# Reordering of the seven-product output projection: weight pieces, PSUM use order, operand sums and their signals across PE, ACT and DVE

A Trainium2 kernel in raw Bass, reviewed for correctness before it was run.

## The reference

~~~python
import jax, jax.numpy as jnp
from jax import lax
import numpy as np
D_MODEL = 1024
BATCH = 1
SEQ = 2048
DEPTH = 1
MEM_LEN = 256
N_MIXERS = 2
CHUNK = 64
NORM_EPS = 1e-6
GLA_HEADS = 4
GLA_DK = (D_MODEL // 2) // GLA_HEADS
GLA_DV = D_MODEL // GLA_HEADS
GLA_GATE_RANK = 16
GLA_TAU = 16.0
HGRN_EXPAND = 128
HGRN_HEADS = D_MODEL // HGRN_EXPAND
HGRN_DF = HGRN_EXPAND
HGRN_FDIM = HGRN_HEADS * HGRN_DF
HGRN_DI = D_MODEL // HGRN_HEADS
XA_HEADS = 4
XA_DH = 128
XA_DIM = XA_HEADS * XA_DH
MLP_HIDDEN = 4 * D_MODEL
MIX_OUT_DIM = D_MODEL + XA_DIM
GLA_SPLITS = (GLA_HEADS * GLA_DK, GLA_HEADS * GLA_DK, GLA_HEADS * GLA_DV, GLA_GATE_RANK, D_MODEL, XA_DIM)
HGRN_SPLITS = (HGRN_FDIM, HGRN_FDIM, D_MODEL, D_MODEL, XA_DIM)
GLA_IN_DIM = sum(GLA_SPLITS)
HGRN_IN_DIM = sum(HGRN_SPLITS)
kernel_name = "hybrid_gla_hgrn2_memxattn_sqrelu"
def rms_norm(x, gain):
    x32 = x.astype(jnp.float32)
    y = x32 * lax.rsqrt(jnp.mean(x32 * x32, axis=-1, keepdims=True) + NORM_EPS)
    return (y * gain.astype(jnp.float32)).astype(x.dtype)
def split_cols(a, sizes):
    idx = [int(v) for v in np.cumsum(sizes)[:-1]]
    return jnp.split(a, idx, axis=-1)
def chunked_gated_linear_attention(q, k, v, log_decay):
    B, T, H, dk = q.shape
    dv = v.shape[-1]
    n = T // CHUNK
    def to_chunks(a):
        return a.astype(jnp.float32).reshape(B, n, CHUNK, H, a.shape[-1]).transpose(1, 0, 3, 2, 4)
    causal = jnp.tril(jnp.ones((CHUNK, CHUNK), dtype=bool))[None, None, :, :, None]
    def step(S, inp):
        qb, kb, vb, gb = inp
        b = jnp.cumsum(gb, axis=2)
        rel = jnp.exp(jnp.where(causal, b[:, :, :, None, :] - b[:, :, None, :, :], -jnp.inf))
        attn = jnp.einsum('bhtd,bhsd,bhtsd->bhts', qb, kb, rel)
        o = (jnp.einsum('bhtd,bhdv->bhtv', qb * jnp.exp(b), S)
             + jnp.einsum('bhts,bhsv->bhtv', attn, vb))
        b_last = b[:, :, -1, :]
        S = (jnp.exp(b_last)[..., None] * S
             + jnp.einsum('bhsd,bhsv->bhdv', kb * jnp.exp(b_last[:, :, None, :] - b), vb))
        return S, o
    S0 = jnp.zeros((B, H, dk, dv), jnp.float32)
    _, o = lax.scan(step, S0, (to_chunks(q), to_chunks(k), to_chunks(v), to_chunks(log_decay)))
    return o.transpose(1, 0, 3, 2, 4).reshape(B, T, H, dv)
def gla_branch(h, w_in, w_gate2, b_gate, out_gain):
    B, T, _ = h.shape
    q, k, v, g_lr, r, xq = split_cols(h @ w_in, GLA_SPLITS)
    q = q.reshape(B, T, GLA_HEADS, GLA_DK) * (GLA_DK ** -0.5)
    k = k.reshape(B, T, GLA_HEADS, GLA_DK)
    v = v.reshape(B, T, GLA_HEADS, GLA_DV)
    z = (g_lr @ w_gate2 + b_gate).astype(jnp.float32)
    log_alpha = (jax.nn.log_sigmoid(z) / GLA_TAU).reshape(B, T, GLA_HEADS, GLA_DK)
    o = chunked_gated_linear_attention(q, k, v, log_alpha)
    o = rms_norm(o, out_gain) * jax.nn.silu(r.astype(jnp.float32)).reshape(B, T, GLA_HEADS, GLA_DV)
    return o.reshape(B, T, D_MODEL).astype(h.dtype), xq
def hgrn2_branch(h, w_in, lower_bound, out_gain):
    B, T, _ = h.shape
    q, f, i, g, xq = split_cols(h @ w_in, HGRN_SPLITS)
    q = jax.nn.silu(q).reshape(B, T, HGRN_HEADS, HGRN_DF) * (HGRN_DF ** -0.5)
    lb = lower_bound.astype(jnp.float32)
    forget = lb + (1.0 - lb) * jax.nn.sigmoid(f.astype(jnp.float32))
    k = (1.0 - forget).reshape(B, T, HGRN_HEADS, HGRN_DF)
    log_f = jnp.log(forget).reshape(B, T, HGRN_HEADS, HGRN_DF)
    i = i.reshape(B, T, HGRN_HEADS, HGRN_DI)
    o = chunked_gated_linear_attention(q, k, i, log_f)
    o = rms_norm(o, out_gain) * jax.nn.silu(g.astype(jnp.float32)).reshape(B, T, HGRN_HEADS, HGRN_DI)
    return o.reshape(B, T, D_MODEL).astype(h.dtype), xq
def memory_cross_attention(xq, m, w_kv):
    B, T, _ = xq.shape
    km, vm = split_cols(m @ w_kv, (XA_DIM, XA_DIM))
    qh = xq.reshape(B, T, XA_HEADS, XA_DH)
    km = km.reshape(B, -1, XA_HEADS, XA_DH)
    vm = vm.reshape(B, -1, XA_HEADS, XA_DH)
    scores = jnp.einsum('bthd,bmhd->bhtm', qh, km).astype(jnp.float32) * (XA_DH ** -0.5)
    p = jax.nn.softmax(scores, axis=-1).astype(vm.dtype)
    out = jnp.einsum('bhtm,bmhd->bthd', p, vm)
    return out.reshape(B, T, XA_DIM)
def sq_relu_mlp(h, w_up, w_down):
    u = jax.nn.relu(h @ w_up)
    return (u * u) @ w_down
def setup_inputs(seed: int = 0) -> dict:
    key = jax.random.key(seed)
    ks = jax.random.split(key, 20)
    n_gla = len(range(0, DEPTH, N_MIXERS))
    n_hgrn = len(range(1, DEPTH, N_MIXERS))
    f32 = jnp.float32
    def w(k, shape, fan_in):
        return jax.random.normal(k, shape, f32) * (fan_in ** -0.5)
    def gain(k, shape):
        return 1.0 + 0.02 * jax.random.normal(k, shape, f32)
    return {
        "x": jax.random.normal(ks[0], (BATCH, SEQ, D_MODEL), f32),
        "mem": jax.random.normal(ks[1], (BATCH, MEM_LEN, D_MODEL), f32),
        "norm_mix": gain(ks[2], (DEPTH, D_MODEL)),
        "norm_mem": gain(ks[3], (DEPTH, D_MODEL)),
        "w_kv": w(ks[4], (DEPTH, D_MODEL, 2 * XA_DIM), D_MODEL),
        "w_out": w(ks[5], (DEPTH, MIX_OUT_DIM, D_MODEL), MIX_OUT_DIM),
        "norm_mlp": gain(ks[6], (DEPTH, D_MODEL)),
        "w_up": w(ks[7], (DEPTH, D_MODEL, MLP_HIDDEN), D_MODEL),
        "w_down": w(ks[8], (DEPTH, MLP_HIDDEN, D_MODEL), MLP_HIDDEN),
        "gla_w_in": w(ks[9], (n_gla, D_MODEL, GLA_IN_DIM), D_MODEL),
        "gla_w_gate2": w(ks[10], (n_gla, GLA_GATE_RANK, GLA_HEADS * GLA_DK), GLA_GATE_RANK),
        "gla_b_gate": 0.1 * jax.random.normal(ks[11], (n_gla, GLA_HEADS * GLA_DK), f32),
        "gla_out_gain": gain(ks[12], (n_gla, GLA_DV)),
        "hgrn_w_in": w(ks[13], (n_hgrn, D_MODEL, HGRN_IN_DIM), D_MODEL),
        "hgrn_lower_bounds": 0.1 * jax.random.normal(ks[14], (DEPTH, HGRN_FDIM), f32),
        "hgrn_out_gain": gain(ks[15], (n_hgrn, HGRN_DI)),
        "final_norm": gain(ks[16], (D_MODEL,)),
    }
def reference(x, mem, norm_mix, norm_mem, w_kv, w_out, norm_mlp, w_up, w_down,
              gla_w_in, gla_w_gate2, gla_b_gate, gla_out_gain,
              hgrn_w_in, hgrn_lower_bounds, hgrn_out_gain, final_norm):
    p = jax.nn.softmax(hgrn_lower_bounds.astype(jnp.float32), axis=0)
    lower_bounds = jnp.cumsum(p, axis=0) - p[0]
    for i in range(DEPTH):
        j = i // N_MIXERS
        h = rms_norm(x, norm_mix[i])
        m = rms_norm(mem, norm_mem[i])
        if i % N_MIXERS == 0:
            y_mix, xq = gla_branch(h, gla_w_in[j], gla_w_gate2[j], gla_b_gate[j], gla_out_gain[j])
        else:
            y_mix, xq = hgrn2_branch(h, hgrn_w_in[j], lower_bounds[i], hgrn_out_gain[j])
        y_mem = memory_cross_attention(xq, m, w_kv[i])
        x = x + jnp.concatenate([y_mix, y_mem.astype(y_mix.dtype)], axis=-1) @ w_out[i]
        x = x + sq_relu_mlp(rms_norm(x, norm_mlp[i]), w_up[i], w_down[i])
    return rms_norm(x, final_norm)
_drawn_inputs = setup_inputs
def setup_inputs(seed=0):
    import zlib
    import numpy as np
    out = dict(_drawn_inputs(seed))
    spreads = {}
    factors = {'norm_mix': 2.81,
     'norm_mem': 8.0,
     'norm_mlp': 9.997,
     'gla_out_gain': 18.874,
     'final_norm': 8.103}
    for name, (base, spread) in spreads.items():
        noise = np.random.default_rng([zlib.crc32(name.encode()), seed]).standard_normal(out[name].shape)
        drawn = base * np.exp(spread * noise) if base else spread * noise
        out[name] = __import__('jax').numpy.asarray(drawn.astype(out[name].dtype))
    for name, factor in factors.items():
        out[name] = (out[name] * factor).astype(out[name].dtype)
    return out
~~~

## The kernel before

This version deadlocked:

~~~text
DeadlockException: Deadlock detected!
simulate(): machine quiescent with 47 timeline(s) still parked — deadlock:
  core 0 I-15387: parked on DeviceAcquire { device: Engine { engine: PE, component: WAIT_STAGE }, role: OTHER, parts: DeviceParts { mask: 65535, mode: 0 } }
  core 0 I-15387: parked on SemWait { wait: SyncWait { sync_type: semaphore, id: 110, ant_name: Some("bank_read2"), wait_mode: sem_ge_imm, wait_value: Some(51), wait_reg: None }, receive_overhead_ns: 29 }
  core 0 I-15388: parked on DeviceAcquire { device: Engine { engine: PE, component: WAIT_STAGE }, role: OTHER, parts: DeviceParts { mask: 65535, mode: 0 } }
  core 0 I-15389: parked on DeviceAcquire { device: Engine { engine: PE, component: WAIT_STAGE }, role: OTHER, parts: DeviceParts { mask: 65535, mode: 0 } }
  core 0 I-15390: parked on DeviceAcquire { device: Engine { engine: PE, component: WAIT_STAGE }, role: OTHER, parts: DeviceParts { mask: 65535, mode: 0 } }
  core 0 I-15391: parked on DeviceAcquire { device: Engine { engine: PE, component: WAIT_STAGE }, role: OTHER, parts: DeviceParts { mask: 65535, mode: 0 } }
  core 0 I-15392: parked on DeviceAcquire { device: Engine { engine: PE, component: WAIT_STAGE }, role: OTHER, parts: DeviceParts { mask: 65535, mode: 0 } }
  core 0 I-15394: parked on DeviceAcquire { device: Engine { engine: PE, component: WAIT_STAGE }, role: OTHER, parts: DeviceParts { mask: 65535, mode: 0 } }
[cut]
~~~

Parts that the change does not touch are left out, as marked.

~~~python
from contextlib import ExitStack
import numpy as np
import concourse.bass as bass
from concourse import mybir
F32 = mybir.dt.float32
F32R = mybir.dt.float32r
BF16 = mybir.dt.bfloat16
U8 = mybir.dt.uint8
ALU = mybir.AluOpType
ACT = mybir.ActivationFunctionType
AX_X = mybir.AxisListType.X
P = 128
D = 1024
KD = D // P
SEQ = 2048
BLOCK = 512
BLOCKS = SEQ // BLOCK
TILES = BLOCK // P
MEM = 256
MT = MEM // P
HEADS = 4
DK = 128
DV = 256
RANK = 16
PAIR = 2 * RANK
TAU = 16.0
XH = 4
XD = XH * P
HIDDEN = 4 * D
EPS = 1e-6
QSCALE = DK ** -0.5
XSCALE = P ** -0.5
COL_Q = 0
COL_K = COL_Q + HEADS * DK
COL_V = COL_K + HEADS * DK
COL_G = COL_V + HEADS * DV
COL_R = COL_G + RANK
COL_XQ = COL_R + D
SPANS = [32, 8, 2]
RUNGS = len(SPANS) + 1
NEAR = 0
KINDS = [(1, 3, 0), (2, 2, 96), (3, 1, 160)]
COLS = 192
ODD = P // 2
LINE = 512
QUERY_DECAY = RUNGS - 1
KEY_DECAY = QUERY_DECAY + 1
DECAYS = KEY_DECAY + 1
CHUNK = 2048
FCOLS = CHUNK // KD
KG = 4
C_XQ, C_Q, C_K, C_V, C_R = 0, 2, 4, 6, 10
C_OUT = C_R + 4
OUT_ORDER = (2, 0, 1)
KV_CHUNKS = 4
UPS = HIDDEN // FCOLS
GROUPS = 4
DEPTH = UPS // GROUPS
NEXT_X = 15
RING = DEPTH + 1
HALF = BLOCK // 2
OPERANDS = 7
A11, A12, A22, S1, S2, S3, S4 = range(OPERANDS)
B11, B21, B22, T1, T3, T4, T2 = range(7)
PRODUCTS = [("M1", A11, B11, 2, True, (0, 0)), ("M5", S1, T1, 4, True, (1, 1)), ("M6", S2, T2, 2, False, (0, 1)),
            ("M3", S4, B22, 4, False, (0, 1)), ("M7", S3, T3, 2, False, (1, 1)), ("M2", A12, B21, 6, True, (0, 0)),
            ("M4", A22, T4, 2, False, (1, 0))]
OUT_PIECES = [[("M1", "m", 0)], [("M5", "m", 0)], [("M1", "y", 0), ("M1", "y", 2)], [("M2", "m", 0), ("M2", "y", 0)],
              [("M2", "y", 2), ("M5", "y", 0)], [("M5", "y", 2), ("M6", "m", 0)], [("M6", "y", 0), ("M6", "y", 2)],
              [("M7", "m", 0), ("M7", "y", 0)], [("M7", "y", 2), ("M3", "m", 0)], [("M3", "y", 0), ("M3", "y", 2)],
              [("M4", "m", 0), ("M4", "y", 0)], [("M4", "y", 2)]]
OUT_BANKS = {"M1": 2, "M6": 2, "M7": 2, "M4": 2, "M5": 4, "M3": 4, "M2": 6}
OPERANDS_OF = {name: (a, b, quarter) for name, a, b, _, _, quarter in PRODUCTS}
ORDERED = {"M2": "M1", "M3": "M6", "M7": "M5"}
Y_PLACE = {S4: 0, S3: 1, S1: 2, S2: 3}
MEM_PLACE = {S1: 0, S2: 1, S3: 2, S4: 3}
Y_LOWS = [(0, 0), (1, 0), (0, 1), (1, 1), (2, 1), (3, 1)]
MLP = []
for _g in range(GROUPS):
    _first = 0 if _g == 0 else DEPTH * _g + 1
    MLP += [("up", c) for c in range(_first, min(DEPTH * (_g + 1) + 1, UPS))]
    MLP += [("down", _g, j) for j in range(len(PRODUCTS))]
LAST_UP = MLP.index(("up", UPS - 1))
PIECES = 2
MIX_STEPS = UPS
OUT_MIX = 6
NEXT_X_TILES = {3: (0, 1), 4: (2, 3), 5: (4, 5), 6: (6, 7)}
MIX_EARLY = 6
MIX_IN_OUT = 8
STEPS = 2 * (C_OUT - C_V)
# ... lines 91 to 118 left out
def block_uses(plain):
# ... lines 120 to 155 left out
    if plain:
        yield from plain_output_uses()
    else:
        yield from output_uses()
    for what in MLP:
        if what[0] == "up":
# ... lines 162 to 178 left out
        yield 4 + g, ("hT", 1, g)
def output_uses():
    def products(*names):
        for name in names:
            for pair in range(2):
                yield OUT_BANKS[name] + pair, ("out", name, pair)
    def transposed(*tiles):
        for c, p in tiles:
            yield (c if c < 2 else p), ("oT", c, p)
    yield from products("M1")
    yield from transposed((0, 0), (1, 0))
    yield from products("M5")
    yield from state_uses("o", 3, False)
    yield from transposed((0, 1), (1, 1), (2, 0), (2, 1), (3, 0), (3, 1))
    yield from state_uses("kT", 3, False)
    yield from products("M2")
    yield from state_uses("su", 3, False)
    yield from products("M6", "M7", "M3", "M4")
    for g in range(KD // 2):
        yield (6, 7, 4, 5)[g], ("hT", 0, g)
    for g in range(KD // 2):
        yield (2, 3, 6, 7)[g], ("hT", 1, g)
def attention_uses(i):
    for p in range(2):
        yield 2 + p, ("score", i - C_Q, p)
    if i > C_Q:
        for p in range(2):
            yield 6 + p, ("pT", i - C_Q - 1, p)
def state_uses(what, c, plain):
    last = c == TILES - 1
    if what == "kT":
        yield 0 if last else 2, ("kT", c)
    elif what == "su":
        for p in range(2):
            yield ((6 if plain else 0) + p if last else 3 - p), ("su", c, p)
# ... lines 214 to 218 left out
STATE_STEPS = {8: [("kT", 0)], 9: [("su", 0), ("o", 0)], 10: [("kT", 1)], 11: [("su", 1), ("o", 1)],
               12: [("kT", 2)], 13: [("su", 2), ("o", 2)]}
EARLY = UseOrder(early_uses())
# ... lines 222 to 226 left out
FIRST, OTHERS = Layout(6, True), Layout(len(OUT_PIECES), False)
def layout(n):
    return OTHERS if n else FIRST
def build(nc, x, mem, norm_mix, norm_mem, w_kv, w_out, norm_mlp, w_up, w_down, w_in, w_gate2, b_gate,
          out_gain, final_norm, rung_masks, identity, scan_mask, x_columns, mem_columns, w_mix, w_out_mix, out):
    with ExitStack() as ctx:
        def sb(name, shape, dt=F32):
            return ctx.enter_context(nc.sbuf_tensor(name, shape, dt))
        def sem(name):
            return ctx.enter_context(nc.semaphore(name))
        sb("first_line", [P, LINE // 4 - 32])
        h_hi = sb("h_hi", [P, KD, BLOCK], F32R)
        with ExitStack() as low:
            h_lo = low.enter_context(nc.sbuf_tensor("h_lo", [P, KD, BLOCK], F32R))
# ... lines 241 to 272 left out
        with ExitStack() as mixers:
            def mx(name, shape, dt=F32):
                return mixers.enter_context(nc.sbuf_tensor(name, shape, dt))
# ... lines 276 to 288 left out
            with ExitStack() as low:
                mem_lo = low.enter_context(nc.sbuf_tensor("mem_lo", [P, XH, BLOCK], F32R))
# ... lines 291 to 293 left out
        with ExitStack() as mlp:
            u_hi = mlp.enter_context(nc.sbuf_tensor("u_hi", [P, RING, OPERANDS, HALF], F32R))
            u_lo = mlp.enter_context(nc.sbuf_tensor("u_lo", [P, RING, OPERANDS, HALF], F32R))
            mlp.enter_context(nc.sbuf_tensor("before_sr", [P, 256], F32))
            xres = mlp.enter_context(nc.sbuf_tensor("xres", [P, TILES, D], F32))
            xin = mlp.enter_context(nc.sbuf_tensor("xin", [P, TILES, D], F32))
            u_parts = mlp.enter_context(nc.sbuf_tensor("u_parts", [P, 8, HALF], F32))
        with ExitStack() as norm:
            hn = norm.enter_context(nc.sbuf_tensor("hn", [P, TILES, D], F32))
        with ExitStack() as mix:
            mix.enter_context(nc.sbuf_tensor("before_y_rows", [P, 47 * 256], F32))
            over_y_and_state = mix.enter_context(nc.sbuf_tensor("over_y_and_state", [P, 4, 512], F32))
        with ExitStack() as sums:
            sums.enter_context(nc.sbuf_tensor("over_q", [P, 8 * 256], F32))
            y_sum = sums.enter_context(nc.sbuf_tensor("y_sum", [P, 4, 2 * BLOCK], F32))
            sums.enter_context(nc.sbuf_tensor("over_b", [P, 11 * 256], F32))
            late_rows = sums.enter_context(nc.sbuf_tensor("late_rows", [P, TILES, BLOCK], F32))
            sums.enter_context(nc.sbuf_tensor("before_mem_sum", [P, 60 * 256], F32))
            mem_sum = sums.enter_context(nc.sbuf_tensor("mem_sum", [P, 4, BLOCK], F32))
            sums.enter_context(nc.sbuf_tensor("before_mem_a21", [P, BLOCK], F32))
            mem_a21 = sums.enter_context(nc.sbuf_tensor("mem_a21", [P, BLOCK], F32))
        with ExitStack() as split:
            y_hi_q = split.enter_context(nc.sbuf_tensor("y_hi_q", [P, 2, 2 * BLOCK], F32R))
            y_sum_lo = split.enter_context(nc.sbuf_tensor("y_sum_lo", [P, 4, 2 * BLOCK], F32R))
            mem_hi_b = split.enter_context(nc.sbuf_tensor("mem_hi_b", [P, 2, BLOCK], F32R))
            y_hi_b = split.enter_context(nc.sbuf_tensor("y_hi_b", [P, 2 * BLOCK], F32R))
            split.enter_context(nc.sbuf_tensor("before_inner_state", [P, 19 * 256], F32))
            y_hi_s = split.enter_context(nc.sbuf_tensor("y_hi_s", [P, 2 * BLOCK], F32R))
            split.enter_context(nc.sbuf_tensor("before_mem_sum_lo", [P, 48 * 256], F32))
            mem_sum_lo = split.enter_context(nc.sbuf_tensor("mem_sum_lo", [P, 4, BLOCK], F32R))
            mem_hi_e = split.enter_context(nc.sbuf_tensor("mem_hi_e", [P, 2, BLOCK], F32R))
        y_sum_hi = {S4: y_hi_q[:, 0, :], S1: y_hi_q[:, 1, :], S2: y_hi_b[:], S3: y_hi_s[:]}
        mem_sum_hi = {S1: mem_hi_e[:, 0, :], S2: mem_hi_e[:, 1, :], S3: mem_hi_b[:, 0, :], S4: mem_hi_b[:, 1, :]}
        mix_slots = [over_y_and_state[:], sr[:, 4:8, :], u_parts[:].rearrange("p (b x) t -> p b (x t)", b=4)]
        mix_slots += [xin[:, 2 * s:2 * s + 2, :].rearrange("p t (b c) -> p (t b) c", b=2) for s in range(2)]
# ... lines 329 to 332 left out
        rstd_rows = xin[:, 1, 0:BLOCK]
        memory_diag = xres[:, 0, 0:MEM]
        memory_rstd = xres[:, 0, MEM:2 * MEM]
        gain_mem = q[:, 0, 0:KD]
        states = [carried_state, inner_state]
# ... lines 338 to 345 left out
        banks = ctx.enter_context(nc.psum_tensor("banks", [P, 8, 512], F32))
# ... lines 347 to 399 left out
        o_ssq_ready = Signal(sem("o_ssq_ready"), 0, TILES)
        o_ms_ready = Signal(sem("o_ms_ready"), 0, TILES)
        o_rstd_ready = Signal(sem("o_rstd_ready"), 0, TILES)
        part_loaded = [Signal(sem(f"part_loaded{s}"), 0, sum(is_mixed(parts) for parts in OUT_PIECES[s::2]), 16, 0)
                       for s in range(2)]
        y_hi_ready = Signal(sem("y_hi_ready"), 0, len(Y_LOWS), 1, 2 * TILES)
        mix_ready = Signal(sem("mix_ready"), 0, len(Y_LOWS), 1, 2 * TILES)
        y_sum_ready = Signal(sem("y_sum_ready"), 0, 4, 1, 0)
        y_sum_hi_ready = Signal(sem("y_sum_hi_ready"), 0, 4, 1, 0)
        y_sum_lo_ready = Signal(sem("y_sum_lo_ready"), 0, 4, 1, 0)
        mem_sum_step = Signal(sem("mem_sum_step"), 0, 4, 1, 0)
        mem_sum_hi_ready = Signal(sem("mem_sum_hi_ready"), 0, 4, 1, 0)
        mem_sum_lo_ready = Signal(sem("mem_sum_lo_ready"), 0, 4, 1, 0)
        square_ready = Signal(sem("square_ready"), 0, 2 * UPS)
        sums_ready = Signal(sem("sums_ready"), 0, UPS)
        u_hi_ready = Signal(sem("u_hi_ready"), 0, 2 * UPS)
        u_ready = Signal(sem("u_ready"), 2, 2 * UPS)
        sums_order = (S1, S2, S3, S4)
        mix_loaded = [sem(f"mix_loaded{s}") for s in range(6)]
        mix_made = sem("mix_made")
        mix_step = sem("mix_step")
        mix_stored = [sem(f"mix_stored{s}") for s in range(6)]
        out_ready = Signal(sem("out_ready"), 0, TILES)
        dve_step = sem("dve_step")
        def bank_count(n, name, more):
            uses = layout(n).uses
            bank, index = uses.place[name]
            ahead = FIRST.uses.count[bank] + (n - 1) * OTHERS.uses.count[bank] if n else 0
            return bank, EARLY.count[bank] + ahead + index + more
        def full(n, name):
            bank, count = bank_count(n, name, 1)
            return bank_full[bank], count
        def empty(n, name):
            bank, count = bank_count(n, name, 0)
            return bank_read[bank], count
# ... lines 435 to 525 left out
        def _(sp):
# ... lines 527 to 570 left out
            def store_out(n, row, t):
                sp.wait_ge(*out_ready.at(n, t - TILES))
                sp.dma_start(out_tiles[:, row + t:row + t + 1, :], xres[:, t:t + 1, :]).then_inc(out_stored.sem, 16)
            def load_block(n, x_row, x_next, x_col, out_row, first):
                c_mlp, chunks = enter_block(n)
                for i in range(1, c_mlp):
# ... lines 577 to 593 left out
                    if i == C_OUT + (3 if first else 5):
                        sp.wait_ge(*read(n, ("oT", TILES - 1, 1)))
                        sp.dma_start(xres[:, :, :], x_tiles[:, x_row:x_row + TILES, :])\
                            .then_inc(xres_loaded.sem, 16)
                    if first:
# ... lines 599 to 643 left out
            load_kv(3)
            sp.dma_start(xres[:, 0:MT, :], mem_tiles).then_inc(mem_loaded, 16)
            load(0, 0, chunk_source(0), KD)
            for tile, source in [(scanm[:], scan_mask), (masks[:], rung_masks), (gain_o[:], out_gain),
# ... lines 648 to 775 left out
        def _(act):
# ... lines 777 to 786 left out
            def split_hi_out(n, i):
# ... lines 788 to 800 left out
                else:
                    for piece in range(PIECES):
                        split_hi_piece(n, i, piece)
            def square(which, t, source, n=None):
                before = t - 2 if which == 0 else which * TILES + t - 2
                if n is not None:
# ... lines 807 to 840 left out
            for t in range(2):
                square(1, t, xin)
            first_split_hi(2)
            act.wait_ge(*xin_loaded.early(0))
            for t in range(2, TILES):
                square(1, t, xin)
            act.wait_ge(w2_loaded, 16 * (3 * PAIR // RANK))
            nc.scalar.activation(w2_parts[:], w2_raw, ACT.Copy)
# ... lines 849 to 852 left out
            for m in range(MT):
                square(0, m, xres)
            for k in range(KD // 2):
                first_x_high(k)
# ... lines 857 to 867 left out
            for n in range(BLOCKS):
# ... lines 869 to 893 left out
                def attention_hi(t):
                    for p in range(2):
                        act.wait_ge(*full(n, ("pv", t, p)))
                        if n:
                            to = (mem_sum[:, MEM_PLACE[S3], :], mem_sum[:, MEM_PLACE[S4], :], mem_a21[:],
                                  mem_sum[:, MEM_PLACE[S1], :])[2 * (t // 2) + p]
                            to = to.rearrange("p (k t) -> p k t", k=2)[:, :, (t % 2) * P:(t % 2 + 1) * P]
                            nc.scalar.activation(to, heads_of(bank(("pv", t, p))[:, 0:2 * P], 2), ACT.Copy)
# ... lines 902 to 978 left out
                def y_high(c, p):
                    act.wait_ge(*read(n, ("oT", c, p)))
                    row = row_of(c, p) if n else y_row(c)
                    nc.scalar.activation(at_chunk(h_hi[:, 4 * p:4 * p + 4, :], c), heads_of(row), ACT.Copy)\
                        .then_inc(y_hi_ready.sem, 1)
                def mem_sum_high(e):
                    act.wait_ge(*mem_sum_step.at(n, {S1: 2, S2: 2, S3: 0, S4: 3}[e]))
                    nc.scalar.activation(mem_sum_hi[e], mem_sum[:, MEM_PLACE[e], :], ACT.Copy)\
                        .then_inc(mem_sum_hi_ready.sem, 1)
                def y_sum_high(e):
                    act.wait_ge(*y_sum_ready.at(n, sums_order.index(e)))
                    if e == S3:
                        act.wait_ge(*read(n, ("su", TILES - 1, 1)))
                    nc.scalar.activation(y_sum_hi[e], y_sum[:, Y_PLACE[e], :], ACT.Copy)\
# ... lines 993 to 1000 left out
                for hs in range(STEPS):
# ... lines 1002 to 1027 left out
                    if n and hs in (12, 14):
                        mem_sum_high((S1, S2)[hs // 2 - 6])
                gate_tanh(KD - 1)
                next_chunk(C_OUT)
# ... lines 1032 to 1034 left out
                    for c in range(TILES - 1):
                        if c == 1:
                            o_norm(TILES - 1)
                        y_high(c, 0)
                    y_high(TILES - 1, 0)
                    next_chunk(C_OUT + 1)
                    for c in range(TILES):
                        y_high(c, 1)
                else:
                    for c, p in Y_LOWS[:2]:
                        y_high(c, p)
                    next_chunk(C_OUT + 1)
                    o_square(TILES - 1)
                    o_norm(TILES - 1)
                    for c, p in Y_LOWS[2:4]:
                        y_high(c, p)
                    next_chunk(C_OUT + 2)
                    mem_sum_high(S3)
                    mem_sum_high(S4)
                    keys_back(TILES - 1)
                    next_chunk(C_OUT + 3)
                    y_sum_high(S1)
                    y_sum_high(S2)
                    next_chunk(C_OUT + 4)
                    y_sum_high(S3)
                    y_sum_high(S4)
                    next_chunk(C_OUT + 5)
                    for c, p in Y_LOWS[4:]:
                        y_high(c, p)
                def h_high(h, g):
                    act.wait_ge(*full(n, ("hT", h, g)))
                    for j in range(2):
                        last = nc.scalar.activation(h_hi[:, 2 * g + j, h * 256:(h + 1) * 256],
                                                    bank(("hT", h, g))[:, j * 256:(j + 1) * 256], ACT.Copy,
                                                    scale=gain_mlp[:, 2 * g + j:2 * g + j + 1])
                    last.then_inc(hi_part.sem, 1)
                if n == 0:
                    for i in range(C_OUT + 2, c_mlp):
                        next_chunk(i)
                    for t in range(TILES):
                        if t == TILES - 1:
                            h_high(0, 0)
                            h_high(0, 1)
                        act.wait_ge(*read(n, ("out", 1, t)))
                        square(0, t, xres, n)
                else:
                    for i in range(C_OUT + 6, c_mlp - 1):
                        next_chunk(i)
                    for name, pair in (("M3", 0), ("M3", 1), ("M4", 0)):
                        act.wait_ge(*read(n, ("out", name, pair)))
                        square(0, pair if name == "M3" else 2, xres, n)
                    next_chunk(c_mlp - 1)
                    h_high(0, 0)
                    h_high(0, 1)
                    act.wait_ge(*read(n, ("out", "M4", 1)))
                    square(0, 3, xres, n)
                for h, g in [(0, 2), (0, 3), (1, 0), (1, 1), (1, 2), (1, 3)]:
                    h_high(h, g)
                def relu_square(c, f):
                    part = b_parts if f else a_parts
                    act.wait_ge(*full(n, ("up", c, f)))
                    act.wait_ge(*u_ready.at(n, 2 * c - 1))
                    nc.scalar.activation(part, banks[:, f, :].rearrange("p (h t) -> p h t", h=2), ACT.Relu)\
                        .then_inc(bank_read[f], 1)
                    act.wait_ge(*read(n, ("up", c, f)))
                    nc.scalar.activation(part, part, ACT.Square).then_inc(square_ready.sem, 1)
                def u_high(c, sums):
                    if sums:
# ... lines 1103 to 1114 left out
                for s, what in enumerate(MLP):
# ... lines 1116 to 1141 left out
                    if g == 1 and 1 <= j <= TILES:
                        if j == 1:
                            act.wait_ge(*xin_loaded.at(n, 0))
                        square(1, j - 1, xin, n)
                    if g == GROUPS - 1:
                        if j == 0:
# ... lines 1148 to 1152 left out
                        if j == len(PRODUCTS) - 1:
                            for t in range(2):
                                act.wait_ge(*read(n, ("down", g, "M2", t)))
                                square(2, t, xres, n)
                for t in range(2, TILES):
                    act.wait_ge(*read(n, ("down", GROUPS - 1, "M4", t - 2)))
                    square(2, t, xres, n)
        @block.vector
        def _(dve):
# ... lines 1162 to 1254 left out
            for n in range(BLOCKS):
# ... lines 1256 to 1402 left out
                def mem_sums(step):
                    s1, s2, s3, s4 = (mem_sum[:, MEM_PLACE[e], :] for e in (S1, S2, S3, S4))
                    to, a, b, op, behind = [(s3, s3, mem_a21[:], ALU.subtract, None), (s2, s1, s3, ALU.subtract, 0),
                                            (s1, s1, mem_a21[:], ALU.add, None), (s4, s4, s2, ALU.subtract, 1)][step]
                    if behind is not None:
                        dve.wait_ge(*mem_sum_step.at(n, behind))
                    nc.vector.tensor_tensor(to, a, b, op).then_inc(mem_sum_step.sem, 1)
                def y_sums(*which):
                    a11, a21 = (rows[:].rearrange("p c x -> p (c x)") for rows in (scratch, y_rows))
                    a12, a22 = (late_rows[:, 2 * t:2 * t + 2, :].rearrange("p c x -> p (c x)") for t in range(2))
                    s1, s2, s3, s4 = (y_sum[:, Y_PLACE[e], :] for e in sums_order)
                    for e in which:
                        to, a, b, op = {S1: (s1, a21, a22, ALU.add), S2: (s2, s1, a11, ALU.subtract),
                                        S3: (s3, a11, a21, ALU.subtract), S4: (s4, a12, s2, ALU.subtract)}[e]
                        if e == S1:
                            for p in range(2):
                                dve.wait_ge(*read(n, ("oT", TILES - 1, p)))
                        elif e != S3:
                            dve.wait_ge(*y_sum_ready.at(n, {S2: 0, S4: 1}[e]))
                        nc.vector.tensor_tensor(to, a, b, op).then_inc(y_sum_ready.sem, 1)
                def mem_sum_low(e):
                    dve.wait_ge(*mem_sum_hi_ready.at(n, sums_order.index(e)))
                    dve.wait_ge(*mem_sum_step.at(n, 3))
                    nc.vector.tensor_tensor(mem_sum_lo[:, MEM_PLACE[e], :], mem_sum[:, MEM_PLACE[e], :],
                                            mem_sum_hi[e].bitcast(F32), ALU.subtract)\
                        .then_inc(mem_sum_lo_ready.sem, 1)
                def y_sum_low(e):
                    dve.wait_ge(*y_sum_hi_ready.at(n, sums_order.index(e)))
                    dve.wait_ge(*y_sum_ready.at(n, {S1: 1, S2: 3, S3: 2, S4: 3}[e]))
                    nc.vector.tensor_tensor(y_sum_lo[:, Y_PLACE[e], :], y_sum[:, Y_PLACE[e], :],
                                            y_sum_hi[e].bitcast(F32), ALU.subtract)\
                        .then_inc(y_sum_lo_ready.sem, 1)
                for f in range(2):
                    dve.wait_ge(*read(n, ("q", 2 + f)))
                if n:
                    dve.wait_ge(mix_stored[5], 16 * slot_uses(5, n))
                plain_queries(0)
                near_gaps(0)
                rung_gaps(0, 1)
                for hs in range(STEPS):
                    i, c = C_V + hs // 2, hs // 4
                    if hs:
                        take_rung((hs - 1) // 4, (hs - 1) % 4)
                    if hs % 4 == 0 and c:
                        plain_queries(c)
                    if hs % 2 == 0:
# ... lines 1449 to 1463 left out
                    if n:
                        for step in {8: (0, 1), 9: (2,), 11: (3,)}.get(hs, ()):
                            mem_sums(step)
                        if hs in (13, 15):
                            mem_sum_low((S1, S2)[hs // 2 - 6])
                take_rung(TILES - 1, RUNGS - 1)
                silu(KD - 1)
# ... lines 1471 to 1476 left out
                    update_state(TILES - 1)
                    for c in range(TILES):
                        gate_output(c, 1)
                else:
                    for c in range(2):
                        gate_output(c, 0)
                    next_chunk(C_OUT + 1)
                    o_mean_square(TILES - 1)
                    for c, p in ((0, 1), (1, 1), (2, 0), (2, 1)):
                        gate_output(c, p)
                    next_chunk(C_OUT + 2)
                    for p in range(2):
                        gate_output(TILES - 1, p)
                    y_sums(S1, S2)
                    next_chunk(C_OUT + 3)
                    update_state(TILES - 1)
                    y_sum_low(S1)
                    y_sums(S3, S4)
                    next_chunk(C_OUT + 4)
                def add_out(name, t, cols):
                    dve.wait_ge(*full(n, name))
                    nc.vector.tensor_tensor(xres[:, t, cols], bank(name), xres[:, t, cols], ALU.add)\
                        .then_inc(bank_read[bank_of(name)], 1)
                def norm_ms(which, t):
                    dve.wait_ge(*ssq_ready.at(n, which * TILES + t))
                    mean_square(which, t)
                def norm_scale(which, t, source, to):
                    dve.wait_ge(*rstd_ready.at(n, which * TILES + t))
                    scale_tile(which, t, source, to)
                def h_low(h, g):
                    dve.wait_ge(*hi_part.at(n, 2 * TILES + h * (KD // 2) + g))
                    for j in range(2):
                        at, part = slice(h * 256, (h + 1) * 256), slice(j * 256, (j + 1) * 256)
                        last = nc.vector.scalar_tensor_tensor(
                            out=h_lo[:, 2 * g + j, at], in0=bank(("hT", h, g))[:, part],
                            scalar=gain_mlp[:, 2 * g + j:2 * g + j + 1], in1=h_hi[:, 2 * g + j, at].bitcast(F32),
                            op0=ALU.mult, op1=ALU.subtract)
                    last.then_inc(bank_read[bank_of(("hT", h, g))], 1)
                def add_product(name, pairs=(0, 1)):
                    row, col = OPERANDS_OF[name][2]
                    for pair in pairs:
# ... lines 1518 to 1520 left out
                if n == 0:
# ... lines 1522 to 1524 left out
                            dve.wait_ge(*xres_loaded.at(n, 0))
                            for t in range(TILES):
                                add_out(("out", 0, t), t, slice(0, 512))
                    second = slice(512, 1024)
                    add_out(("out", 1, 0), 0, second)
                    norm_ms(0, 0)
                    for t in range(1, TILES):
                        add_out(("out", 1, t), t, second)
                        norm_scale(0, t - 1, xres, hn)
                        if t < TILES - 1:
                            norm_ms(0, t)
                else:
                    dve.wait_ge(*xres_loaded.at(n, 0))
                    add_product("M1")
                    y_sum_low(S2)
                    next_chunk(C_OUT + 5)
                    add_product("M2")
                    mem_sum_low(S3)
                    y_sum_low(S3)
                    next_chunk(C_OUT + 6)
                    add_product("M5")
                    mem_sum_low(S4)
                    y_sum_low(S4)
                    next_chunk(C_OUT + 7)
                    add_product("M6")
                    next_chunk(C_OUT + 8)
                    add_product("M7")
                    next_chunk(C_OUT + 9)
                    next_chunk(C_OUT + 10)
                    add_product("M3")
                    for t in range(2):
                        norm_ms(0, t)
                    for t in range(2):
                        norm_scale(0, t, xres, hn)
                    add_product("M4", (0,))
                    split_lo_piece(n, c_mlp, 0)
                    norm_ms(0, 2)
                    split_lo_piece(n, c_mlp, 1)
                    norm_scale(0, 2, xres, hn)
                    add_product("M4", (1,))
                h_low(0, 0)
                h_low(0, 1)
                norm_ms(0, TILES - 1)
                h_low(0, 2)
                norm_scale(0, TILES - 1, xres, hn)
                h_low(0, 3)
                for g in range(KD // 2):
                    h_low(1, g)
                restart()
                def final_scale(t):
                    dve.wait_ge(*rstd_ready.at(n, 2 * TILES + t))
                    nc.vector.scalar_tensor_tensor(out=xres[:, t, :], in0=xres[:, t, :], scalar=rstd[:, 2, t:t + 1],
                                                   in1=gain_fin[:], op0=ALU.mult, op1=ALU.mult)\
                        .then_inc(out_ready.sem, 1)
# ... lines 1579 to 1595 left out
                def add_down(g, j):
                    name, _, _, _, _, (row, col) = PRODUCTS[j]
                    for pair in range(2):
                        if name == "M3":
                            dve.wait_ge(*read(n, ("down", g, "M6", pair)))
                        add_out(("down", g, name, pair), 2 * row + pair, slice(512 * col, 512 * (col + 1)))
                def next_x_low(k):
# ... lines 1603 to 1648 left out
                def final_scale(t):
                    dve.wait_ge(*rstd_ready.at(n, 2 * TILES + t))
                    nc.vector.scalar_tensor_tensor(out=xres[:, t, :], in0=xres[:, t, :], scalar=rstd[:, 2, t:t + 1],
                                                   in1=gain_fin[:], op0=ALU.mult, op1=ALU.mult)\
                        .then_inc(out_ready.sem, 1)
# ... lines 1654 to 1663 left out
        def _(pe):
            pieces_done = [0]
            def after_chunk(ins):
                if pieces_done[0]:
                    ins.then_inc(weights_used.sem, pieces_done[0])
                pieces_done[0] = 0
            def chunk_done(when=True):
                pieces_done[0] = PIECES if when else 0
            def product(to, left, right, start, stop, goes_on=False):
                after_chunk(pe.matmul(to, left[0], right[0], start=start, stop=False, skip_group_check=goes_on))
# ... lines 1674 to 1747 left out
            def pe_block(n):
# ... lines 1749 to 1888 left out
                def out_operand(name, part, pair):
# ... lines 1890 to 1903 left out
                    return lambda k: (hi[:, k * 256 + pair * P:k * 256 + (pair + 1) * P],
                                      lo[:, k * 256 + pair * P:k * 256 + (pair + 1) * P])
                def out_part(i, piece, pairs=(0, 1)):
                    name, part, k0 = out_pieces(i)[piece]
                    operand, begins = OPERANDS_OF[name][0], name in ("M1", "M2", "M5")
                    wh, wl = as_kblocks(w_hi, i % 2, KG), as_kblocks(w_lo, i % 2, KG)
                    pe.wait_ge(*hi_split.at(n, PIECES * i + piece))
                    pe.wait_ge(*lo_split.at(n, PIECES * i + piece))
                    if operand in sums_order:
                        ready = y_sum_lo_ready if part == "y" else mem_sum_lo_ready
                        pe.wait_ge(*ready.at(n, sums_order.index(operand)))
                    for pair in pairs:
                        if part == "m":
                            pe.wait_ge(*empty(n, ("out", name, pair)))
                        elif operand not in sums_order:
                            c, p = {A11: 0, A12: 0, A22: 2}[operand] + pair, int(operand != A11)
                            pe.wait_ge(*mix_ready.at(n, Y_LOWS.index((c, p))))
# ... lines 1921 to 1926 left out
                def out_chunk(i):
                    pieces = len(out_pieces(i))
                    for piece in range(pieces):
                        out_part(i, piece)
                        pieces_done[0] = PIECES // pieces
                feature_part(0, 0, ("xq", 0))
                feature_part(0, 1, ("xq", 1))
# ... lines 1934 to 1995 left out
                else:
# ... lines 1997 to 2001 left out
                    output_transposes(0, 1)
                    output_transposes(1, 1)
                    out_part(C_OUT + 2, 0)
                    pieces_done[0] = 1
                    output_transposes(2, 0)
                    output_transposes(2, 1)
                    out_part(C_OUT + 2, 1, (0,))
                    output_transposes(3, 0)
                    output_transposes(3, 1)
                    out_part(C_OUT + 2, 1, (1,))
                    pieces_done[0] = 1
                    state_step("kT", TILES - 1)
                    out_part(C_OUT + 3, 0)
                    pieces_done[0] = 1
                    state_step("su", TILES - 1)
                    out_part(C_OUT + 3, 1)
                    pieces_done[0] = 1
                    for i in range(C_OUT + 4, c_mlp - 2):
                        out_chunk(i)
                    for piece in range(2):
                        out_part(c_mlp - 2, piece, (0,))
                    out_part(c_mlp - 1, 0, (0,))
                    for piece in range(2):
                        out_part(c_mlp - 2, piece, (1,))
                        pieces_done[0] = 1
                    out_part(c_mlp - 1, 0, (1,))
                    pieces_done[0] = PIECES
                def h_transposes(h):
                    pe.wait_ge(*normed.at(n, 2 * h + 1))
                    for g in range(KD // 2):
                        name = ("hT", h, g)
                        pe.wait_ge(*empty(n, name))
                        for j in range(2):
                            for t in range(2):
                                last = pe.transpose(bank(name)[:, (2 * j + t) * P:(2 * j + t + 1) * P],
                                                    hn[:, 2 * h + t, (2 * g + j) * P:(2 * g + j + 1) * P], ident[:])
                        last.then_inc(bank_full[bank_of(name)], 1)
# ... lines 2039 to 2063 left out
                def down_part(s, pair, steps):
# ... lines 2065 to 2070 left out
                    for k in steps:
                        c = DEPTH * g + k
                        pe.wait_ge(*u_ready.at(n, 2 * c + (operand >= S1)))
                        last = product(to, (u_hi[:, c % RING, operand, at], u_lo[:, c % RING, operand, at]),
                                       (wh[:, k, :], wl[:, k, :]), begins and k == 0, k == DEPTH - 1, not begins)
# ... lines 2076 to 2085 left out
                def down_chunk(s):
# ... lines 2087 to 2091 left out
                    if not ends:
                        pieces_done[0] = 1
                    wait_piece(s, 1)
                    down_part(s, 0, (2, 3))
                    down_part(s, 1, (2, 3))
                    pieces_done[0] = PIECES if ends else 1
                def last_group_start(s):
                    for more in range(2):
# ... lines 2100 to 2102 left out
                        if more == 0:
                            pieces_done[0] = 1
                        wait_piece(s + more, 1)
                        for pair in range(2):
# ... lines 2107 to 2109 left out
                    for pair in range(2):
                        down_part(s, pair, (3,))
                    pieces_done[0] = 2
                    for pair in range(2):
                        down_part(s + 1, pair, (3,))
                    pieces_done[0] = 1
                h_transposes(0)
                first_up_chunk()
# ... lines 2118 to 2127 left out
IN_NAMES = ["x", "mem", "norm_mix", "norm_mem", "w_kv", "w_out", "norm_mlp", "w_up", "w_down", "gla_w_in",
            "gla_w_gate2", "gla_b_gate", "gla_out_gain", "final_norm"]
BY_PARTITION = ("norm_mix", "norm_mem", "norm_mlp", "gla_b_gate", "gla_out_gain")
# ... lines 2131 to 2144 left out
def kernel(**inputs):
    import concourse.bacc as bacc
    from concourse.bass_utils import run_bass_kernel_spmd
    nc = bacc.Bacc("TRN2", target_bir_lowering=False, num_devices=1, dynamic_dma_scratch_size=2048)
    arrays, args = {}, []
    def give(name, a):
        a = np.ascontiguousarray(a)
        arrays[name] = a
        args.append(nc.dram_tensor(name, a.shape, mybir.dt.from_np(a.dtype), kind="ExternalInput").ap())
# ... lines 2154 to 2163 left out
    out = nc.dram_tensor("out", (SEQ, D), F32, kind="ExternalOutput").ap()
    w_mix = nc.dram_tensor("w_mix", (P, GROUPS, 4, DEPTH, 512), F32, kind="Internal").ap()
    w_out_mix = nc.dram_tensor("w_out_mix", (P, 4, OUT_MIX, 512), F32, kind="Internal").ap()
# ... lines 2167 to 2170 left out
~~~

## The change

In blocks after the first, the output projection now runs product M3 before M7, so the first two row tiles of the residual finish earlier and their normalisation overlaps the remaining products. The piece table, the PSUM use order, the order of the operand sums and the per-engine schedules are moved together. DVE adds M6 before it splits the chunk that needs M6's weight slot back. PE finishes M7 one pair at a time so that M4 can start on the first bank sooner.

~~~diff
--- before.py
+++ after.py
@@ -66,9 +66,9 @@
             ("M3", S4, B22, 4, False, (0, 1)), ("M7", S3, T3, 2, False, (1, 1)), ("M2", A12, B21, 6, True, (0, 0)),
             ("M4", A22, T4, 2, False, (1, 0))]
 OUT_PIECES = [[("M1", "m", 0)], [("M5", "m", 0)], [("M1", "y", 0), ("M1", "y", 2)], [("M2", "m", 0), ("M2", "y", 0)],
               [("M2", "y", 2), ("M5", "y", 0)], [("M5", "y", 2), ("M6", "m", 0)], [("M6", "y", 0), ("M6", "y", 2)],
-              [("M7", "m", 0), ("M7", "y", 0)], [("M7", "y", 2), ("M3", "m", 0)], [("M3", "y", 0), ("M3", "y", 2)],
+              [("M3", "m", 0), ("M3", "y", 0)], [("M3", "y", 2), ("M7", "m", 0)], [("M7", "y", 0), ("M7", "y", 2)],
               [("M4", "m", 0), ("M4", "y", 0)], [("M4", "y", 2)]]
 OUT_BANKS = {"M1": 2, "M6": 2, "M7": 2, "M4": 2, "M5": 4, "M3": 4, "M2": 6}
 OPERANDS_OF = {name: (a, b, quarter) for name, a, b, _, _, quarter in PRODUCTS}
 ORDERED = {"M2": "M1", "M3": "M6", "M7": "M5"}
@@ -192,9 +192,9 @@
     yield from transposed((0, 1), (1, 1), (2, 0), (2, 1), (3, 0), (3, 1))
     yield from state_uses("kT", 3, False)
     yield from products("M2")
     yield from state_uses("su", 3, False)
-    yield from products("M6", "M7", "M3", "M4")
+    yield from products("M6", "M3", "M7", "M4")
     for g in range(KD // 2):
         yield (6, 7, 4, 5)[g], ("hT", 0, g)
     for g in range(KD // 2):
         yield (2, 3, 6, 7)[g], ("hT", 1, g)
@@ -413,9 +413,9 @@
         square_ready = Signal(sem("square_ready"), 0, 2 * UPS)
         sums_ready = Signal(sem("sums_ready"), 0, UPS)
         u_hi_ready = Signal(sem("u_hi_ready"), 0, 2 * UPS)
         u_ready = Signal(sem("u_ready"), 2, 2 * UPS)
-        sums_order = (S1, S2, S3, S4)
+        sums_order = (S1, S2, S4, S3)
         mix_loaded = [sem(f"mix_loaded{s}") for s in range(6)]
         mix_made = sem("mix_made")
         mix_step = sem("mix_step")
         mix_stored = [sem(f"mix_stored{s}") for s in range(6)]
@@ -1048,17 +1048,17 @@
                     o_norm(TILES - 1)
                     for c, p in Y_LOWS[2:4]:
                         y_high(c, p)
                     next_chunk(C_OUT + 2)
+                    mem_sum_high(S4)
                     mem_sum_high(S3)
-                    mem_sum_high(S4)
                     keys_back(TILES - 1)
                     next_chunk(C_OUT + 3)
                     y_sum_high(S1)
                     y_sum_high(S2)
                     next_chunk(C_OUT + 4)
+                    y_sum_high(S4)
                     y_sum_high(S3)
-                    y_sum_high(S4)
                     next_chunk(C_OUT + 5)
                     for c, p in Y_LOWS[4:]:
                         y_high(c, p)
                 def h_high(h, g):
@@ -1077,13 +1077,16 @@
                             h_high(0, 1)
                         act.wait_ge(*read(n, ("out", 1, t)))
                         square(0, t, xres, n)
                 else:
-                    for i in range(C_OUT + 6, c_mlp - 1):
+                    for i in range(C_OUT + 6, c_mlp - 2):
                         next_chunk(i)
-                    for name, pair in (("M3", 0), ("M3", 1), ("M4", 0)):
-                        act.wait_ge(*read(n, ("out", name, pair)))
-                        square(0, pair if name == "M3" else 2, xres, n)
+                    for t in range(2):
+                        act.wait_ge(*read(n, ("out", "M3", t)))
+                        square(0, t, xres, n)
+                    next_chunk(c_mlp - 2)
+                    act.wait_ge(*read(n, ("out", "M4", 0)))
+                    square(0, 2, xres, n)
                     next_chunk(c_mlp - 1)
                     h_high(0, 0)
                     h_high(0, 1)
                     act.wait_ge(*read(n, ("out", "M4", 1)))
@@ -1427,9 +1430,9 @@
                                             mem_sum_hi[e].bitcast(F32), ALU.subtract)\
                         .then_inc(mem_sum_lo_ready.sem, 1)
                 def y_sum_low(e):
                     dve.wait_ge(*y_sum_hi_ready.at(n, sums_order.index(e)))
-                    dve.wait_ge(*y_sum_ready.at(n, {S1: 1, S2: 3, S3: 2, S4: 3}[e]))
+                    dve.wait_ge(*y_sum_ready.at(n, {S1: 1, S2: 2, S4: 2, S3: 3}[e]))
                     nc.vector.tensor_tensor(y_sum_lo[:, Y_PLACE[e], :], y_sum[:, Y_PLACE[e], :],
                                             y_sum_hi[e].bitcast(F32), ALU.subtract)\
                         .then_inc(y_sum_lo_ready.sem, 1)
                 for f in range(2):
@@ -1490,9 +1493,9 @@
                     y_sums(S1, S2)
                     next_chunk(C_OUT + 3)
                     update_state(TILES - 1)
                     y_sum_low(S1)
-                    y_sums(S3, S4)
+                    y_sums(S4, S3)
                     next_chunk(C_OUT + 4)
                 def add_out(name, t, cols):
                     dve.wait_ge(*full(n, name))
                     nc.vector.tensor_tensor(xres[:, t, cols], bank(name), xres[:, t, cols], ALU.add)\
@@ -1538,23 +1541,23 @@
                     add_product("M1")
                     y_sum_low(S2)
                     next_chunk(C_OUT + 5)
                     add_product("M2")
+                    mem_sum_low(S4)
+                    y_sum_low(S4)
+                    next_chunk(C_OUT + 6)
+                    add_product("M5")
                     mem_sum_low(S3)
                     y_sum_low(S3)
-                    next_chunk(C_OUT + 6)
-                    add_product("M5")
-                    mem_sum_low(S4)
-                    y_sum_low(S4)
+                    add_product("M6")
                     next_chunk(C_OUT + 7)
-                    add_product("M6")
                     next_chunk(C_OUT + 8)
-                    add_product("M7")
+                    add_product("M3")
                     next_chunk(C_OUT + 9)
-                    next_chunk(C_OUT + 10)
-                    add_product("M3")
                     for t in range(2):
                         norm_ms(0, t)
+                    add_product("M7")
+                    next_chunk(C_OUT + 10)
                     for t in range(2):
                         norm_scale(0, t, xres, hn)
                     add_product("M4", (0,))
                     split_lo_piece(n, c_mlp, 0)
@@ -2015,10 +2018,14 @@
                     pieces_done[0] = 1
                     state_step("su", TILES - 1)
                     out_part(C_OUT + 3, 1)
                     pieces_done[0] = 1
-                    for i in range(C_OUT + 4, c_mlp - 2):
+                    for i in range(C_OUT + 4, C_OUT + 9):
                         out_chunk(i)
+                    for pair in range(2):
+                        for piece in range(2):
+                            out_part(C_OUT + 9, piece, (pair,))
+                            pieces_done[0] = pair
                     for piece in range(2):
                         out_part(c_mlp - 2, piece, (0,))
                     out_part(c_mlp - 1, 0, (0,))
                     for piece in range(2):
~~~

## The check

The check is the build for the chip, then a run in the instruction-level simulator with its race detector on. The run must end, and the outputs must be finite and agree with the reference within bounds. The ways it can end:

A. it passes
B. a data race: two accesses to the same memory (SBUF, PSUM or DRAM) that nothing orders, a PSUM bank conflict among them
C. a semaphore race: a wait that different increments can meet, or an increment or clear that is not ordered with a wait and can change what the wait sees
D. deadlock or hang: instructions wait on each other for ever, whether the build finds the cycle, the simulator stops, or the run times out
E. NaN or inf turns up in an output or on the way
F. wrong values: finite, but they differ from the reference by more than the check allows
G. a read of memory that was never written or still holds another tile's data, or an access out of bounds
H. the build refuses the kernel: no space, an operand or instruction that the hardware rules do not allow, or a check of the builder such as low-precision accumulation
I. the chip stops the program with an error

## The review, before the run

**The old deadlock.** `after_chunk` attaches the `weights_used` increment to the next instruction given to it, in these chunks the first matmul of the following piece.
- Before the change, chunk C_OUT+6 was released by M7's first matmul. That matmul waited on bank 2 until DVE had read M6.
- DVE ran `next_chunk(C_OUT + 7)`, which needs that release, before `add_product("M6")`. This matches the parked `bank_read2` wait.

**The new schedule.** `next_chunk(i)` is taken to split chunk i+1 into the slot of chunk i-1.
- C_OUT+6 is released by M3's first matmul, which needs M5 read; DVE adds M5 earlier.
- C_OUT+7 is released by M3 y2, which has no new bank wait.
- C_OUT+8 is released by M7 y0. M7 m needed M6 read, and M6 is now added before `next_chunk(C_OUT + 7)`.
- C_OUT+9 is released by M4's first matmul. It needs M7 pair 0 read, and `add_product("M7")` precedes `next_chunk(C_OUT + 10)`.
- ACT splits through C_OUT+10, squares tiles 0 and 1 after M3, then splits C_OUT+11. No cycle is visible.

**Release counts.** In the C_OUT+9 loop, `pieces_done[0] = pair` gives 0, 0, 1, 1. That is two releases for two pieces, as required.

**PSUM.** M1, M6, M7 and M4 accumulate in banks 2 and 3, and M5 then M3 in banks 4 and 5. Swapping M3 with M7 leaves the order within each bank and the use counts unchanged. Tiles 0 and 1 are complete after M3 and tiles 2 and 3 after M4, which matches the squares.

**Signal order.** `sums_order = (S1, S2, S4, S3)` gives indices S1=0, S2=1, S4=2, S3=3.
- ACT's `mem_sum_high` and `y_sum_high`, DVE's low parts, and PE's waits (M5, M6, M3, M7) all follow it.
- `mem_sums` unpacks a literal `(S1, S2, S3, S4)`, so it is safe.
- `y_sum_lo` lies exactly over `y_sum` (both at words 2048 to 6144 of their stacks, if these share a base). `y_sum_low(S2)` must therefore follow S4's sum, and index 2 is correct for that.

**The least trusted place** is the unpacking in `y_sums`, which the change leaves alone:

`s1, s2, s3, s4 = (y_sum[:, Y_PLACE[e], :] for e in sums_order)`

Here `sums_order` is used positionally as well as for signal order. With the new tuple, `s3` becomes `y_sum[:, Y_PLACE[S4], :]`, place 0. `s4` becomes the slice for S3, place 1. Now trace `y_sums(S4, S3)` at n = 1:
1. The S4 entry computes `a12 - s2` into `s4`, which is place 1, and raises `y_sum_ready` to index 2.
2. The S3 entry computes `a11 - a21` into `s3`, which is place 0, and raises index 3. It has no wait.
3. ACT's `y_sum_high(S4)` waits only for index 2, then reads `y_sum[:, Y_PLACE[S4], :]`, which is place 0.

DVE's write in step 2 and ACT's read in step 3 touch the same bytes, and index 2 says nothing about step 2. The Trainium skill, "Trainium Architecture — The Big Picture", states that engines synchronise only through semaphores.

ACT's preceding `next_chunk(C_OUT + 4)` supplies no accidental order. It needs chunk C_OUT+3 released, which depends on DVE's `next_chunk(C_OUT + 3)`, and that runs before `y_sums(S4, S3)`.

`y_sum_low(S4)` likewise waits for index 2 while the last write to its input carries index 3.

If this race went unreported, M3 would use A11−A21 and M7 would use A12−S2 in the activation rows. ACT might even take its high part from stale bytes. Either gives finite but wrong outputs in blocks 1 to 3. Block 0 uses the plain path and is unaffected.

**Other checks.** No shape, dtype or allocation changes. The overlaid bytes were very probably written earlier by the mixer, so NaN is unlikely. Hidden chunk-loading code could hold a dependence on the piece order, but the race comes earlier in the block.

Chances: A 3%, B 80%, C 1%, D 4%, E 1%, F 9%, G 1%, H 1%, I 0%.

Forecast: B

## The result

The version read memory that it had not written, or went out of bounds.

~~~text
RuntimeError: Attempt to read data for sbuf tensor y_sum (id: 68) accessed memory that's potentially conflicting with
  - k (line 275, 
~~~

## The repair

A later version passed the same check. Against the failing version:

~~~diff
--- before.py
+++ after.py
@@ -1407,19 +1407,19 @@
                     s1, s2, s3, s4 = (mem_sum[:, MEM_PLACE[e], :] for e in (S1, S2, S3, S4))
                     to, a, b, op, behind = [(s3, s3, mem_a21[:], ALU.subtract, None), (s2, s1, s3, ALU.subtract, 0),
                                             (s1, s1, mem_a21[:], ALU.add, None), (s4, s4, s2, ALU.subtract, 1)][step]
                     if behind is not None:
                         dve.wait_ge(*mem_sum_step.at(n, behind))
                     nc.vector.tensor_tensor(to, a, b, op).then_inc(mem_sum_step.sem, 1)
                 def y_sums(*which):
                     a11, a21 = (rows[:].rearrange("p c x -> p (c x)") for rows in (scratch, y_rows))
                     a12, a22 = (late_rows[:, 2 * t:2 * t + 2, :].rearrange("p c x -> p (c x)") for t in range(2))
-                    s1, s2, s3, s4 = (y_sum[:, Y_PLACE[e], :] for e in sums_order)
+                    s1, s2, s3, s4 = (y_sum[:, Y_PLACE[e], :] for e in (S1, S2, S3, S4))
                     for e in which:
                         to, a, b, op = {S1: (s1, a21, a22, ALU.add), S2: (s2, s1, a11, ALU.subtract),
                                         S3: (s3, a11, a21, ALU.subtract), S4: (s4, a12, s2, ALU.subtract)}[e]
                         if e == S1:
                             for p in range(2):
                                 dve.wait_ge(*read(n, ("oT", TILES - 1, p)))
                         elif e != S3:
                             dve.wait_ge(*y_sum_ready.at(n, {S2: 0, S4: 1}[e]))
                         nc.vector.tensor_tensor(to, a, b, op).then_inc(y_sum_ready.sem, 1)
~~~

## Why

**The cause.** The change set `sums_order = (S1, S2, S4, S3)` so that the S4 signals would come before the S3 signals. That tuple served two purposes. Most uses ask for a position, as in `sums_order.index(e)`. One use, in `y_sums`, unpacks it into names in a fixed order:

`s1, s2, s3, s4 = (y_sum[:, Y_PLACE[e], :] for e in sums_order)`

With the new tuple the third slice is the one for S4 and the fourth is the one for S3. `Y_PLACE = {S4: 0, S3: 1, S1: 2, S2: 3}` then gives `s3` place 0 and `s4` place 1. The dictionary below it still says `S4: (s4, a12, s2, ALU.subtract)`, so the S4 sum goes to place 1 and the S3 sum to place 0. S1 and S2 are unaffected.

**How the message arises.** In a block with n > 0:
1. DVE's `y_sums(S1, S2)` writes places 2 and 3 and raises `y_sum_ready` for indices 0 and 1.
2. DVE's `y_sums(S4, S3)` first writes place 1 and raises index 2.
3. ACT's `y_sum_high(S4)` waits on `y_sum_ready.at(n, sums_order.index(e))`, which is index 2. It then reads `y_sum[:, Y_PLACE[e], :]`, which is place 0.
4. Place 0 gets its first `y_sum` write only from the S3 entry, the second instruction of step 2's call. That write raises index 3, for which `y_sum_high(S4)` does not wait.

`y_sum` is laid over mixer tensors, behind a pad named `over_q`. Until step 4's write the bytes of place 0 still belong to the tensor underneath. The message names a read of `y_sum` and the tensor `k`, which fits ACT's read at step 3 coming before step 4's write. No other printed read of `y_sum` comes before the write of its place: places 1, 2 and 3 are written before the signals that their readers wait for. DVE's own `y_sum_low(S4)` stands after both sums in program order.

**The repair.** It is one line. The unpacking now runs over the literal `(S1, S2, S3, S4)`, so `s4` is place 0 and `s3` is place 1 whatever the signal order. The S4 sum then lands in place 0 with index 2, where ACT waits for exactly that index. The S3 sum lands in place 1 with index 3. `y_sum_low`'s table `{S1: 1, S2: 2, S4: 2, S3: 3}` fits as well.

This is a cure, not a silencing. It restores both the right operand in each place and the order between writer and reader. `mem_sums` already unpacked the literal tuple and needed no change. Since the repair differs in nothing else and passes, the reordered pieces, bank uses and PE loops pass this check as the change left them.

**Not settled.** The message is cut after `k (line 275, `, so it names neither the instruction nor the block, and other tensors may be listed after `k`. That `k` lies exactly under place 0 is inferred from the pad's name, since the allocations between are not printed. The ACT read is inferred as the only printed read that fits. Restoring the old `sums_order` instead is not run, and would not be consistent with the other changed lines.

## On a chip

Yes. Nothing printed makes ACT wait for the write to place 0 before it reads that place, and the Trainium skill ("Trainium Architecture — The Big Picture") says engines synchronise only through semaphores, so the high part of S4 could come from old `k` bytes. By the code, even a late enough read would give M3's activation rows the S3 sum and M7's the S4 sum, so the output would be wrong without any error.

## The review in hindsight

The review named the cause exactly: the positional unpacking in `y_sums`, the swapped places 0 and 1, and ACT's read of place 0 released by index 2 alone. It chose another letter, B, and gave G only 1%.

What lost the letter is a question left unasked. "The overlaid bytes were very probably written earlier by the mixer, so NaN is unlikely" is right as far as it goes, since no NaN was reported, but it does not ask how the simulator treats a read of such bytes. Place 0 has no `y_sum` write before DVE's S3 entry, and ACT is released by the increment of the instruction before that. Here the simulator refuses ACT's read of bytes that still belong to an earlier tensor, so if that read comes first it is reported as such.

Its steps listed DVE's write as 2 and ACT's read as 3, though it also said that index 2 does not order them. By the formula `(N+151)/0.96` on the skill's "VectorE: DVE Perf Modes" page, the S3 sum of 1024 fp32 elements takes about 1.2 µs. An ACT that is already waiting can therefore start its read before that sum is finished. The review did write that ACT "might even take its high part from stale bytes", but counted that only as a way to wrong values.

## What to carry to other kernels

When a tuple that fixes an order is permuted, look up every use of it and separate those that ask for an index from those that unpack it into names. The first kind follows the new order, while the second silently changes which buffer a name means. Where tensors are laid over one another, ask which write through the new tensor first covers the bytes and whether the reader waits for that write. If the read can come first, it may be reported as a read of another tensor's data instead of a race.
